# A change to a kernel

A Trainium2 kernel in raw Bass. Each change is traced through the code before it is run; then its result is given, and at the end why.

## The inputs

From the reference program:

~~~python
D_MODEL = 1024
BATCH = 1
SEQ = 512
DEPTH = 1
DEC_BATCH = 1
DEC_SEQ = 64
PAST_LEN = 256
CHUNK = 64
D_CONV = D_MODEL
CONV_A_WIDTH = 3
N_HEADS = 8
HEAD_K = 128
HEAD_V = 128
KEY_DIM = N_HEADS * HEAD_K
VAL_DIM = N_HEADS * HEAD_V
QKV_DIM = 2 * KEY_DIM + VAL_DIM
CONV_B_WIDTH = 4
D_FF = 4 * D_MODEL
N_ADA = 6
EPS = 1e-6
IN_SPLITS = (D_CONV, D_CONV, D_CONV, KEY_DIM, KEY_DIM, VAL_DIM, VAL_DIM, N_HEADS, N_HEADS, D_MODEL, D_MODEL)
D_IN = sum(IN_SPLITS)
kernel_name = 'hybrid_shortconv_gdn_stream_step'
_drawn_inputs = setup_inputs
def setup_inputs(seed: int = 0) -> dict:
    key = jax.random.key(seed)
    ks = jax.random.split(key, 32)
    nrm = lambda k, shape, s: jax.random.normal(k, shape, jnp.float32) * s
    L = DEPTH
    dt = jnp.exp(jax.random.uniform(ks[20], (L, N_HEADS), jnp.float32, np.log(1e-3), np.log(1e-1)))
    return {
        'x_prompt': nrm(ks[0], (BATCH, SEQ, D_MODEL), 1.0),
        'x_sample': nrm(ks[1], (DEC_BATCH, DEC_SEQ, D_MODEL), 1.0),
        'cache_conv_a': nrm(ks[2], (L, DEC_BATCH, CONV_A_WIDTH - 1, D_CONV), 1.0),
        'cache_conv_qkv': nrm(ks[3], (L, DEC_BATCH, CONV_B_WIDTH - 1, QKV_DIM), 1.0),
        'state_delta': nrm(ks[4], (L, DEC_BATCH, N_HEADS, HEAD_K, HEAD_V), 0.1),
        'c_prompt': nrm(ks[5], (BATCH, D_MODEL), 1.0),
        'c_sample': nrm(ks[6], (DEC_BATCH, D_MODEL), 1.0),
        'ada_w': nrm(ks[7], (L, D_MODEL, N_ADA * D_MODEL), D_MODEL ** -0.5),
        'ada_b': nrm(ks[8], (L, N_ADA * D_MODEL), 0.02),
        'norm1_g': 1.0 + nrm(ks[9], (L, D_MODEL), 0.02),
        'norm2_g': 1.0 + nrm(ks[10], (L, D_MODEL), 0.02),
        'w_in': nrm(ks[11], (L, D_MODEL, D_IN), D_MODEL ** -0.5),
        'conv_a_w': nrm(ks[12], (L, CONV_A_WIDTH, D_CONV), CONV_A_WIDTH ** -0.5),
        'conv_qkv_w': nrm(ks[13], (L, CONV_B_WIDTH, QKV_DIM), CONV_B_WIDTH ** -0.5),
        'a_log': jnp.log(jax.random.uniform(ks[14], (L, N_HEADS), jnp.float32, 1.0, 16.0)),
        'dt_bias': dt + jnp.log(-jnp.expm1(-dt)),
        'out_norm_g': 1.0 + nrm(ks[15], (L, HEAD_V), 0.02),
        'w_a_out': nrm(ks[16], (L, D_CONV, D_MODEL), D_CONV ** -0.5),
        'w_b_out': nrm(ks[17], (L, VAL_DIM, D_MODEL), VAL_DIM ** -0.5),
        'w_o': nrm(ks[18], (L, D_MODEL, D_MODEL), D_MODEL ** -0.5),
        'w_ff1': nrm(ks[19], (L, D_MODEL, D_FF), D_MODEL ** -0.5),
        'w_ff2': nrm(ks[21], (L, D_FF, D_MODEL), D_FF ** -0.5),
        'final_ada_w': nrm(ks[22], (D_MODEL, 2 * D_MODEL), D_MODEL ** -0.5),
        'final_ada_b': nrm(ks[23], (2 * D_MODEL,), 0.02),
        'final_norm_g': 1.0 + nrm(ks[24], (D_MODEL,), 0.02),
    }
def setup_inputs(seed=0):
    import zlib
    import numpy as np
    out = dict(_drawn_inputs(seed))
    spreads = {}
    factors = {'norm2_g': 4.569,
     'out_norm_g': 22.59,
     'final_norm_g': 28.458,
     'final_ada_b': 3.03,
     'cache_conv_a': 5.16}
    for name, (base, spread) in spreads.items():
        noise = np.random.default_rng([zlib.crc32(name.encode()), seed]).standard_normal(out[name].shape)
        drawn = base * np.exp(spread * noise) if base else spread * noise
        out[name] = __import__('jax').numpy.asarray(drawn.astype(out[name].dtype))
    for name, factor in factors.items():
        out[name] = (out[name] * factor).astype(out[name].dtype)
    return out
~~~

## The kernel

This version passes the check below. Parts that the changes do not touch are left out, as marked.

~~~python
import concourse.bass as bass
from concourse import mybir
from concourse.bass import ds
F32 = mybir.dt.float32
F32R = mybir.dt.float32r
ALU = mybir.AluOpType
ACT = mybir.ActivationFunctionType
P = 128
D = 1024
KT = D // P
TP, TS = 512, 64
T = TP + TS
# ... lines 13 to 19 left out
NEXP = LEVELS - 1
# ... lines 21 to 24 left out
N_QKV, N_MIX, N_TAIL, N_WA, N_WB, N_WO, N_FF = 0, 24, 56, 72, 80, 88, 96
N_ALL = 160
# ... lines 27 to 36 left out
class Chain:
    def __init__(self, eng, sem):
        self.eng, self.sem, self.n, self.base = eng, sem, 0, 0
    def link(self, ins):
        ins.then_inc(self.sem, 1)
        self.n += 1
        self.wait()
    def wait(self):
        self.eng.wait_ge(self.sem, self.base + self.n)
    def note(self, ins):
        ins.then_inc(self.sem, 1)
        self.n += 1
# ... lines 49 to 56 left out
def build(nc, t_in, t_out):
    SB0 = -(-nc.sbuf_base // 32) * 32
    cur = [SB0]
    def sb(name, shape, dt=F32, at=None):
        size = 4
        for s in shape[1:]:
            size *= s
        size = -(-size // 32) * 32
        if at is None:
            at = cur[0]
            cur[0] += size
        return nc.alloc_sbuf_tensor_at(name, shape, dt, offset=at)
    def region(size):
        at = cur[0]
# ... lines 71 to 74 left out
    xT = sb("xT", [P, KT, T], at=r_x)
# ... lines 76 to 78 left out
    w_hi = sb("w_hi", [P, SLOT, KT, P], F32R)
    w_lo = sb("w_lo", [P, SLOT, KT, P], F32R)
    r_q, r_k, r_v, r_u = region(TILE8), region(TILE8), region(TILE8), region(TILE8)
    qkv = sb("qkv", [P, NQKV, T], at=r_q)
    Q, K, V = qkv[:, 0:8, :], qkv[:, 8:16, :], qkv[:, 16:24, :]
    U = sb("U", [P, KT, T], at=r_u)
    b_hi = sb("b_hi", [P, KT, T], F32R, at=r_u)
    b_lo = sb("b_lo", [P, KT, T], F32R, at=r_v)
    f_hi = [sb("f0_hi", [P, KT, T], F32R, at=r_q), sb("f1_hi", [P, KT, T], F32R, at=r_v)]
# ... lines 88 to 95 stand in the diff
    neg = sb("neg", [P, CH])
    lvl = sb("lvl", [P, LEVELS, CH])
    vecs = sb("vecs", [P, NVEC])
    mod = sb("mod", [P, 4, 16, 2])
    scales = sb("scales", [P, 3, KT, 2])
    rows = sb("rows", [P, T])
    r_rows = cur[0] - T * 4
    c_act = sb("c_act", [P, KT, 2])
    mrow_l = sb("mrow_l", [P, 512], at=r_rows)
    tokv = sb("tokv", [P, NCH, 12])
    tails = sb("tails", [P, 2, (WB - 1) * NQKV + (WA - 1) * KT])
    bias = sb("bias", [P, 8])
    o_ss = sb("o_ss", [P, 8])
    r_xp = region(2 * 584 * 4)
    xp = sb("xp", [P, 2, 584], at=r_xp)
    r_acc = region(2 * 584 * 4)
    acc = sb("acc", [P, 2, 584], at=r_acc)
    r_ds = cur[0]
# ... lines 114 to 126 left out
    decs = sb("decs", [P, 2, HP, CH], at=r_ds + 10240)
    dec, decb = decs[:, 0], decs[:, 1]
    p1 = sb("p1", [P, HP, CH], at=r_ds + 11264)
    at_ = sb("at", [P, HP, CH], at=r_ds + 12288)
    qkt = sb("qkt", [P, HP, CH], at=r_ds + 13312)
    nb = sb("nb", [P, 3, HP, CH], at=r_ds + 14336)
    mm = sb("mm", [P, 2, HP, CH], at=r_ds + 17408)
    egs = sb("egs", [P, 2, H, CH], at=r_ds + 19456)
    eg, kbe = egs[:, 0], egs[:, 1]
    kdt = sb("kdt", [P, HP, P], at=r_ds + 23552)
    vb = sb("vb", [P, HP, P], at=r_ds + 25600)
    o_tok = sb("o_tok", [P, HP, P], at=r_ds + 25600)
    o_sq = sb("o_sq", [P, P], at=r_ds + 12288)
    st = sb("st", [P, H, P], at=r_ds + 27648)
    AS, FIN0 = 3, 3
    ada_w = sb("ada_w", [P, AS, 2 * D], at=r_ds)
    fin_vu = sb("fin_vu", [P, 4, 2 * D], at=r_v)
# ... lines 144 to 149 stand in the diff
    gp = nc.alloc_psum_tensor("gp", [P, 4, 512], F32)
# ... lines 151 to 156 stand in the diff
    for group in (
            "rows_in x_in ab_in spilled x_back_in gates_spilled decs_in egs_in s_in s_out caches_out "
            "out_done consts zeros_ready pool_ready",
            "dve_own act_own pool_own",
            "h_free fin_full vecs_t vecs_done xt_ready xt_done sq_done ss_all rstd_done t_done hi_split h_ready c_act "
            "ada0_used ada_row_sb ada_t mod_done ada_used ab_hi_done ab_split ab_ready row_a row_v ab_rows "
            "tok_t tok_done",
            "w_hi_done w_lo_done tile_done bank_free",
            "pads_done tails_done acc_free conv_done prod_done u_done prod_free pads_a u_hi u_split",
            "o_free s_done sq_ready ss_ready rkq_done kq_done vc_done dd_done dec_done decb_done kbe_done "
            "tr_ready kkqk_ready at_done tokmul_done nb_done mt_done m0_ready m0_done p1_ready p1_done "
# ... lines 168 to 174 stand in the diff
    raw_full = [nc.alloc_semaphore(f"w_raw_full{i}") for i in range(RAW)]
    ada_full = [nc.alloc_semaphore(f"ada_full{i}") for i in range(8)]
    late_full = [nc.alloc_semaphore(f"late_full{i}") for i in range(AS)]
    A = t_in
    w_in, w_a, w_b, w_o = A["w_in"][0], A["w_a_out"][0], A["w_b_out"][0], A["w_o"][0]
    w_ff1, w_ff2 = A["w_ff1"][0], A["w_ff2"][0]
    def wt(w, col, row=0):
        return w.rearrange("(k p) n -> p k n", p=P)[:, ds(row, KT) if not isinstance(row, int) else slice(row, row + KT),
                                                    ds(col, P)]
    ada_v = A["ada_w"][0].rearrange("(k p) n -> p k n", p=P)
    fin_v = A["final_ada_w"].rearrange("(k p) n -> p k n", p=P)
    def fin_w(k):
# ... lines 187 to 194 stand in the diff
    def _(sp):
        sp.dma_start(x_tok[:, 0:4, :], A["x_prompt"][0].rearrange("(t p) d -> p t d", p=P)).then_inc(S["x_in"], 16)
        sp.dma_start(x_tok[0:TS, 4, :], A["x_sample"][0]).then_inc(S["x_in"], 16)
        def load(n, group, j, src):
            if not (isinstance(group, int) and group == 0):
                value = whole(sp, n - 3)
                sp.wait_ge(S["zeros_ready"], 1)
                sp.wait_ge(S["w_lo_done"], value)
            sp.dma_start(w_raw[:, j, :, :], src).then_inc(raw_full[j], 16)
        for k in range(KT):
            sp.dma_start(ada0_w[:, k, :], ada_v[:, k, 0:2 * D]).then_inc(ada_full[k], 16)
        for j in range(4):
            load(j, 0, j, wt(w_in, C_QKV + j * P))
        sp.wait_ge(S["xt_done"], KT)
        sp.dma_start(x_spill, xT[:, :, :]).then_inc(S["spilled"], 16)
        with sp.Fori(1, NQKV // 4) as i:
            for j in range(4):
                load(4 * i + j, i, j, wt(w_in, C_QKV + j * P + i * (4 * P)))
        sp.wait_ge(S["ab_rows"], 1)
        sp.wait_ge(S["row_a"], 3)
# ... lines 215 to 222 left out
        sp.wait_ge(S["gates_spilled"], 96)
        def gates(c, first=False):
            if not first:
                value = whole(sp, c * NEXP)
                sp.wait_ge(S["zeros_ready"], 1)
                sp.wait_ge(S["m_done"], value)
# ... lines 229 to 232 left out
            value = whole(sp, c + 1)
            sp.wait_ge(S["zeros_ready"], 1)
            sp.wait_ge(S["s_done"], value)
            src = gate_e[ds(c, 1)].rearrange("o q h i -> o (q h i)").to_broadcast([P, 2 * H * CH])
            sp.dma_start(egs[:, :, :, :].rearrange("p q h i -> p (q h i)"), src).then_inc(S["egs_in"], 16)
# ... lines 238 to 248 left out
        with sp.Fori(1, KT // 2) as i:
            for j, c in enumerate((C_Z, C_GB, C_Z + P, C_GB + P)):
                load(N_TAIL + 4 * i + j, i + 14, j, wt(w_in, c + i * (2 * P)))
        def group8(n0, w, col=0, row=0):
            with sp.Fori(0, 2) as i:
                for j in range(4):
                    load(n0 + 4 * i + j, i + n0 // 4, j, wt(w, col + j * P + i * (4 * P), row))
        group8(N_WA, w_a)
        group8(N_WB, w_b)
        sp.wait_ge(S["spilled"], 16)
        sp.wait_ge(S["og_split"], 1 + KT)
        sp.dma_start(x_back[:, :, :], x_spill).then_inc(S["x_back_in"], 16)
        group8(N_WO, w_o)
        group8(N_FF, w_ff1)
        for q in range(3):
# ... lines 264 to 273 stand in the diff
    @block.gpsimd
    def _(pool):
        ch = Chain(pool, S["pool_own"])
        ch.note(pool.memset(ones[:, :], 1.0))
        ch.note(pool.memset(ident[:, :], 0.0))
        ch.note(pool.memset(id64[:, :], 0.0))
        ch.note(pool.memset(neg[:, :], 0.0))
        ch.note(pool.memset(lvl[:, :, :], 0.0))
        ch.note(pool.memset(rows[:, :], 0.0))
        ch.note(pool.memset(bias[:, :], 0.0))
        ch.link(pool.memset(ab_raw[:, :, :], 0.0))
        ch.link(pool.affine_select(out=ident[:, :], in_=ident[:, :], compare_op=ALU.not_equal, fill=1.0, base=0,
                                   pattern=[[-1, P]], channel_multiplier=1))
        pool.memset(bias[:, 2:3], EPS).then_inc(S["consts"], 1)
        pool.memset(bias[:, 3:4], -0.5 * 4.852030263919617).then_inc(S["consts"], 1)
        pool.memset(acc[:, 1, 576:584], 0.0).then_inc(S["zeros_ready"], 1)
# ... lines 290 to 292 left out
        with nc.allow_non_contiguous_dma(reason="16 columns"):
            pool.dma_start(ab_raw[:, :, 0:8], v[:, :, C_AB:C_AB + 8]).then_inc(S["ab_in"], 16)
            pool.dma_start(ab_raw[:, :, 32:40], v[:, :, C_AB + 8:C_AB + 16]).then_inc(S["ab_in"], 16)
            pool.dma_start(bias[0:H, 0:1], A["dt_bias"].rearrange("l h -> h l")).then_inc(S["ab_in"], 16)
            pool.dma_start(bias[0:H, 1:2], A["a_log"].rearrange("l h -> h l")).then_inc(S["ab_in"], 16)
# ... lines 298 to 300 left out
        pool.memset(o_ss[:, 3:4], 0.0).then_inc(S["tmp_free"], 2)
        pool.memset(o_ss[:, 4:5], 0.0).then_inc(S["og_split"], 1)
        pool.memset(o_ss[:, 5:6], 0.0).then_inc(S["prod_free"], 1)
        pool.memset(o_ss[:, 7:8], 0.0).then_inc(S["bank_free"], 2)
        pool.wait_ge(S["bank_free"], 2)
# ... lines 306 to 328 left out
        def conv_edges(i):
            for b in range(2):
                n = 2 * i + b
                pool.wait_ge(S["acc_free"], n + 1)
                pool.tensor_copy(xp[:, b, 515:518], cache_v[:, n, :]).then_inc(S["pads_done"], 1)
                pool.wait_ge(S["bank_free"], n + 1 + 2)
                pool.tensor_copy(tails_v[:, 0, n, :], xp[:, b, 512:515])
                pool.tensor_copy(tails_v[:, 1, n, :], xp[:, b, 579:582]).then_inc(S["tails_done"], 1)
        def chunk_squares(c):
            cols = ds(c * CH, CH) if not isinstance(c, int) else slice(c * CH, c * CH + CH)
            pool.tensor_tensor(sq[:, 0], K[:, :, cols], K[:, :, cols], ALU.mult).then_inc(S["sq_ready"], 1)
            pool.tensor_tensor(sq[:, 1], Q[:, :, cols], Q[:, :, cols], ALU.mult).then_inc(S["sq_ready"], 1)
# ... lines 341 to 351 left out
        def pads(i):
            value = whole(pool, i + 1)
            pool.wait_ge(S["vecs_done"], 1)
            pool.wait_ge(S["prod_free"], value)
            pool.memset(acc[:, 0, 0:2], 0.0)
            pool.tensor_copy(acc[:, 0, 514:516], cache_a[:, i, :]).then_inc(S["pads_a"], 1)
        def tails_of(i):
            pool.wait_ge(S["prod_done"], i + 1)
            pool.tensor_copy(tails_a[:, 0, i, :], acc[:, 0, 512:514])
            pool.tensor_copy(tails_a[:, 1, i, :], acc[:, 0, 578:580]).then_inc(S["tails_done"], 1)
        def chunk_values(c):
# ... lines 363 to 366 left out
            pool.tensor_tensor(vc[:, 0:H:2, :], V[:, 1:H:2, cols], one, ALU.mult).then_inc(S["vc_done"], 1)
        def chunk_blocks(c):
            pool.wait_ge(S["at_done"], c + 1)
            for l in range(LEVELS):
# ... lines 371 to 375 left out
                pool.tensor_tensor(nb[:, l % 3], at_[:, :, :], m, ALU.mult).then_inc(S["nb_done"], 1)
# ... lines 377 to 387 left out
        pool.dma_start(t_out["s_p"][0, 0].rearrange("h k v -> k h v"), st[:, :, :]).then_inc(S["s_out"], 16)
        pool.wait_ge(S["s_out"], 16)
        pool.dma_start(st[:, :, :], A["state_delta"][0, 0].rearrange("h k v -> k h v")).then_inc(S["s_in"], 16)
        chunk_blocks(KT)
        pool.wait_ge(S["s_done"], NCH + 1)
        pool.dma_start(t_out["s_s"][0, 0].rearrange("h k v -> k h v"), st[:, :, :]).then_inc(S["s_out"], 16)
        def ada_load(m):
            if m >= AS:
                pool.wait_ge(S["ada_used"], m - AS + 1)
            r, k = 1 + m // KT, m % KT
            src = ada_v[:, k, 2 * D * r:2 * D * (r + 1)] if r < 3 else fin_v[:, k, :]
            pool.dma_start(ada_w[:, m % AS, :], src).then_inc(late_full[m % AS], 16)
        pool.wait_ge(S["o_free"], NCH + 1)
        for m in range(2 * KT + FIN0):
            ada_load(m)
        pool.wait_ge(S["tile_done"], N_WO)
# ... lines 404 to 409 stand in the diff
            pool.dma_start(t_out[cb][0, 0].rearrange("j (n p) -> (j n) p", p=P), tail_rows[g][0:nb_, :])\
# ... lines 411 to 416 stand in the diff
        def products(n, b, hi, lo, ready=None, start=0, k0=0, k1=KT, freed=None):
            if k0 == 0:
                pe.wait_ge(S["w_lo_done"], n + 1)
                pe.wait_ge(S["bank_free"], n + 1)
            for k in range(k0, k1):
                if ready:
                    pe.wait_ge(S[ready], start + k + 1)
                for wp, ap in ((w_hi, hi), (w_hi, lo), (w_lo, hi)):
                    for h in range(2):
                        last = T_.matmul(gp[:, 2 * b + h, 0:HALF], wp[:, b, k, :],
                                         ap[:, k, h * HALF:(h + 1) * HALF],
                                         start=(k == 0 and wp is w_hi and ap is hi),
                                         stop=(k == KT - 1 and wp is w_lo))
                if freed and k < KT - 1:
                    last.then_inc(S[freed], 1)
            if k1 == KT:
                last.then_inc(S["tile_done"], 1)
        def two_products(n, hi, lo, ready, start, also=None, lag=4):
            for step in range(KT + lag):
# ... lines 436 to 439 left out
                for b, k in ((0, step), (1, step - lag)):
                    if not 0 <= k < KT:
                        continue
                    if k == 0:
                        pe.wait_ge(S["w_lo_done"], n + b + 1)
                        pe.wait_ge(S["bank_free"], n + b + 1)
# ... lines 446 to 453 left out
        def ada_first(k):
            if k == 0:
                pe.wait_ge(S["c_act"], 1)
                pe.wait_ge(S["ada_row_sb"], 1)
# ... lines 458 to 464 left out
        def sums(f, name, a, b, n=0):
# ... lines 466 to 469 left out
            last.then_inc(S["ss_all"], 1)
# ... lines 471 to 492 left out
        def ada_columns(bank, src, n):
            pe.wait_ge(S["ada_row_sb"], n)
# ... lines 495 to 499 left out
        pe.wait_ge(S["mod_done"], 1)
# ... lines 501 to 550 left out
        def first_inverse(c):
            value = whole(pe, c + 1)
            pe.wait_ge(S["pool_ready"], 1)
            pe.wait_ge(S["mt_done"], value)
# ... lines 555 to 558 left out
        def step_p(c, l):
            block_of = whole(pe, c * LEVELS + l + 1)
            sem, value = (S["m0_done"], c + 1) if l == 1 else (S["m_done"], c * NEXP + l - 1)
            value = whole(pe, value)
            pe.wait_ge(S["pool_ready"], 1)
            pe.wait_ge(S["nb_done"], block_of)
            pe.wait_ge(sem, value)
# ... lines 566 to 569 left out
        def step_x(c, l):
            if l == 1:
                pe.wait_ge(S["at_done"], c + 1)
            value = whole(pe, c * NEXP + l)
            pe.wait_ge(S["pool_ready"], 1)
            pe.wait_ge(S["p1_done"], value)
# ... lines 576 to 580 left out
        def s_product(c):
            value = whole(pe, c + 1)
            pe.wait_ge(S["pool_ready"], 1)
            pe.wait_ge(S["kbe_done"], value)
            pe.wait_ge(S["s_done"], value)
            pe.wait_ge(S["tokmul_done"], value)
# ... lines 587 to 591 left out
            pe.wait_ge(S["qd_done"], value)
            for p, hp, h, b, o in heads:
                T_.matmul(B1[b, hp * P:(hp + 1) * P], qd[:, h, :], st[:, h, :], start=(hp == 0), stop=False,
                          skip_group_check=True)
        def v_product(c):
            value, inverse = whole(pe, c + 1), whole(pe, (c + 1) * NEXP)
            pe.wait_ge(S["pool_ready"], 1)
            pe.wait_ge(S["m_done"], inverse)
            pe.wait_ge(S["rhs_done"], value)
# ... lines 601 to 603 left out
        def o_product(c):
            value = whole(pe, c + 1)
            pe.wait_ge(S["pool_ready"], 1)
            pe.wait_ge(S["vn_done"], value)
# ... lines 608 to 669 left out
        def ada_late(r, k):
            m = KT * (r - 1) + k
            if k == 0:
                pe.wait_ge(S["ada_row_sb"], 2 * r + 1)
# ... lines 674 to 682 left out
            last.then_inc(S["ada_used"], 1)
# ... lines 684 to 689 left out
        def total(m):
            pe.wait_ge(S["added"], (m + 1) * (KT - 2))
            for b in range(2):
                if b:
                    if m == 0:
                        ada_late(3, 0)
                    pe.wait_ge(S["squared"], (m + 1) * KT)
                for h, bank in enumerate((B0, B1)):
                    last = T_.matmul(bank[:, 0:HALF], ones[:, :], acc[:, b, h * HALF:(h + 1) * HALF],
                                     start=(b == 0), stop=(b == 1))
            last.then_inc(S["ss_all"], 1)
# ... lines 701 to 704 left out
        group8(N_WA, a_hi, a_lo, "u_split", 0)
        for k in range(KT):
            products(N_WB + k, k % 2, b_hi, b_lo, "og_split", 1)
            ada_late(2, k)
        for n in range(N_WO, N_WO + KT):
            products(n, n % 2, a_hi, a_lo, "y_split", 0)
            if n == N_WO + 1:
                ada_columns(B3, mrow_l, 6)
        total(0)
        for k in range(1, KT - 1):
            ada_late(3, k)
        two_products(N_FF, a_hi, a_lo, "h_ready", KT, lag=0)
        ada_late(3, KT - 1)
        for k in range(2, KT):
            products(N_FF + k, k % 2, a_hi, a_lo)
        for q in range(3):
            group8(N_FF + 8 + 16 * q, a_hi, a_lo)
# ... lines 722 to 745 stand in the diff
        ch = Chain(act, S["act_own"])
        def w_split(n, group, j):
            act.wait_ge(raw_full[j], 16 * (group + 1))
            AC(w_hi[:, j % 2, :, :], w_raw[:, j, :, :], ACT.Copy).then_inc(S["w_hi_done"], 1)
        def bank(b):
            return gp[:, 2 * b:2 * b + 2, 0:HALF]
        def halves(t):
            return t.rearrange("p (h c) -> p h c", h=2)
# ... lines 754 to 756 left out
        row("c_p", A["c_prompt"].rearrange("b (n p) -> (b n) p", p=P))
        row("c_s", A["c_sample"].rearrange("b (n p) -> (b n) p", p=P))
        row("conv_qkv_w", A["conv_qkv_w"][0].rearrange("j (n p) -> (j n) p", p=P))
        row("conv_a_w", A["conv_a_w"][0].rearrange("j (n p) -> (j n) p", p=P))
        row("norm1_g", A["norm1_g"].rearrange("l (n p) -> (l n) p", p=P))
        row("cache_qkv", A["cache_conv_qkv"][0, 0].rearrange("j (n p) -> (j n) p", p=P))
# ... lines 763 to 769 left out
        for f in range(KT):
# ... lines 771 to 778 left out
            if f >= 2:
                act.wait_ge(S["ss_all"], f - 1)
            AC(acc[:, b, 0:T], xT[:, f, :], ACT.Square).then_inc(S["sq_done"], 1)
        def ln_exp():
            act.preload_act_table_set("natural_log_exp_and_others")
        def rstd(out, banks, name, n, scale):
            act.wait_ge(S[name], n)
            for h, bk in enumerate(banks):
                ch.note(AC(out[:, h * HALF:(h + 1) * HALF], bk[:, 0:HALF], ACT.Ln, bias=bias[:, 2:3], scale=scale))
            ch.wait()
            return AC(out[:, :], out[:, :], ACT.Exp, scale=-0.5)
        act.wait_ge(S["ab_in"], 64)
        AC(ab_hi[:, :, :], ab_raw[:, :, :], ACT.Copy).then_inc(S["ab_hi_done"], 1)
        ln_exp()
        rstd(rstd1[:, :], (B0, B3), "ss_all", KT, 1.0 / D).then_inc(S["rstd_done"], 1)
        def ada_rows(bk, dst, n, r):
            act.wait_ge(S["ada0_used"] if r == 0 else S["ada_used"], n)
            AC(dst[:, :], bk[:, :], ACT.Copy).then_inc(S["ada_row_sb"], 1)
        ada_rows(B1, mrow, KT, 0)
        w_split(0, 0, 0)
        def modulated(k, r, b0):
            act.wait_ge(S["mod_done"], (1, 3)[k])
            for f in range(KT):
                act.wait_ge(S["t_done"], k * KT + f + 1)
                t = norm_buf[f % 4]
                ch.link(AC(t[:, 0:TP], t[:, 0:TP], ACT.Identity, scale=scales[:, k, f, 0:1],
                           bias=mod[:, r, b0 + f, 0:1]))
                AC(a_hi[:, f, :], t, ACT.Copy).then_inc(S["hi_split"], 1)
# ... lines 807 to 809 left out
        def gates(part):
# ... lines 811 to 816 left out
            elif part == 1:
# ... lines 818 to 822 left out
                AC(bias[0:H, 5:6], bias[0:H, 4:5], ACT.Copy, scale=-1.0).then_inc(S["row_a"], 1)
            elif part == 2:
# ... lines 825 to 828 left out
                AC(row_e[0:H, :], rows[0:H, :], ACT.Exp).then_inc(S["row_a"], 1)
                AC(rows[64:64 + H, :], row_g[0:H, :], ACT.Exp).then_inc(S["row_a"], 1)
        def qkv_in(n, group, j):
# ... lines 832 to 836 left out
            AC(xp[:, b, 6 + TP:6 + T], gp[:, 2 * b + 1, TP - HALF:HALF], ACT.Copy).then_inc(S["bank_free"], 1)
            w_split(n + 2, group + (j + 2) // 4, (j + 2) % 4)
        def qkv_out(n, b):
            act.wait_ge(S["conv_done"], n + 1)
            AC(qkv[:, n, 0:TP], acc[:, b, 0:TP], ACT.Silu)
            AC(qkv[:, n, TP:T], acc[:, b, TP + 3:T + 3], ACT.Silu).then_inc(S["acc_free"], 1)
# ... lines 843 to 847 left out
        def chunk_norms(c):
# ... lines 849 to 851 left out
            ch.wait()
            AC(sq[:, 0], sq[:, 0], ACT.Exp, scale=-0.5)
            AC(sq[:, 1], sq[:, 1], ACT.Exp, scale=-0.5, bias=bias[:, 3:4]).then_inc(S["rkq_done"], 1)
# ... lines 855 to 866 left out
        def free(n, group, j):
            w_split(n + 2, group + (j + 2) // 4, (j + 2) % 4)
        def evac(n, b, out, func=ACT.Copy, scale=1.0, also=None, value=0):
            act.wait_ge(S["tile_done"], n + 1)
            if also:
                act.wait_ge(S[also], value)
            AC(halves(out), bank(b), func, scale=scale).then_inc(S["bank_free"], 1)
        def chunk_decay(c):
            act.wait_ge(S["dd_done"], c + 1)
            AC(dec, dec, ACT.Exp).then_inc(S["dec_done"], 1)
        def step_copy(c, l):
            act.wait_ge(S["p1_ready"], c * NEXP + l)
            AC(p1[:, :, :], B3[:, 0:HP * CH].rearrange("p (h i) -> p h i", h=HP), ACT.Copy).then_inc(S["p1_done"], 1)
        def chunk_out(c):
            act.wait_ge(S["vn_ready"], c + 1)
            AC(vn[:, :, :], B3.rearrange("p (h v) -> p h v", h=HP), ACT.Copy).then_inc(S["vn_done"], 1)
# ... lines 883 to 886 left out
            AC(o_ss[:, HP:2 * HP], o_ss[:, HP:2 * HP], ACT.Exp, scale=-0.5).then_inc(S["o_rstd"], 1)
            act.wait_ge(S["o_turned"], c + 1)
            AC(Q[:, :, ds(c * CH, CH)], B0.rearrange("p (h i) -> p h i", h=H), ACT.Copy).then_inc(S["o_free"], 1)
# ... lines 890 to 923 left out
        for t in range(2):
            act.wait_ge(S["bank_free"], N_TAIL + 4 + 2)
# ... lines 926 to 928 left out
        def u_split(t):
            if t < KT - 1:
                act.wait_ge(S["h_free"], t + 1)
            else:
                act.wait_ge(S["tile_done"], N_WA)
            AC(a_hi[:, t, :], U[:, t, :], ACT.Copy).then_inc(S["u_hi"], 1)
        def tail4(i, last=False):
# ... lines 936 to 952 left out
        def og_hi(t, e):
            act.wait_ge(S["og_done"], t + 1)
            AC(b_hi[:, t, :], og[e][:, :], ACT.Copy).then_inc(S["og_hi"], 1)
        ln_exp()
        act.wait_ge(S["u_split"], KT)
        with act.Fori(0, 2) as i:
            for j in range(4):
                n, b = N_WA + 4 * i + j, j % 2
                evac(n, b, xp[:, b, 0:T], scale=0.5, also="tmp_free", value=4 * i + j + 1)
                free(n, 18 + i, j)
                if j % 2 == 1:
                    og_hi(4 * i + j - 1, 0)
                    og_hi(4 * i + j, 1)
        with act.Fori(0, 2) as i:
            for j in range(4):
                n, b = N_WB + 4 * i + j, j % 2
                evac(n, b, xp[:, b, 0:T], scale=0.5, also="tmp_free", value=8 + 4 * i + j + 1)
                free(n, 20 + i, j)
# ... lines 971 to 976 stand in the diff
                act.wait_ge(S["added"], m * (KT - 2) + t - 1)
            AC(acc[:, min(t, 1), 0:T], xT[:, t, :], ACT.Square).then_inc(S["squared"], 1)
        act.wait_ge(S["y_split"], KT)
        for t in range(KT):
            n, b = N_WO + t, t % 2
            evac(n, b, xp[:, b, 0:T], also="tmp_free", value=16 + t + 1)
            squared(t, n, 0)
            free(n, 22 + t // 4, t % 4)
        rstd(rstd2[:, :], (B0, B1), "ss_all", KT + 1, 1.0 / D).then_inc(S["rstd_done"], 1)
        modulated(1, 1, KT)
        def ff1(q, n0):
            with act.Fori(0, 2) as i:
                for j in range(4):
                    n, b, t = n0 + 4 * i + j, j % 2, 4 * i + j
                    evac(n, b, xp[:, b, 0:T], also="tmp_free", value=n - N_WA + 1)
                    free(n, n0 // 4 + i, j)
                    act.wait_ge(S["tmp_free"], n - N_WA + 3)
                    AC(f_hi[q % 2][:, t, :], acc[:, b, 0:T], ACT.Copy).then_inc(S["f_hi_done"], 1)
        def ff2(q, n0):
            with act.Fori(0, 2) as i:
                for j in range(4):
                    n, b = n0 + 4 * i + j, j % 2
                    evac(n, b, xp[:, b, 0:T], also="tmp_free", value=n - N_WA + 1)
                    free(n, n0 // 4 + i, j)
        ff1(0, N_FF)
        ada_rows(B2, mrow_l, 3 * KT, 3)
# ... lines 1003 to 1035 stand in the diff
        TT, TS_, STT = V_.tensor_tensor, V_.tensor_scalar, V_.scalar_tensor_tensor
        ch = Chain(dve, S["dve_own"])
        GR = ((0, slice(0, TP)), (1, slice(TP, T)))
        def lo_split(n, j):
            dve.wait_ge(S["w_hi_done"], n + 1)
            TT(w_lo[:, j % 2, :, :], w_raw[:, j, :, :], w_hi[:, j % 2, :, :].bitcast(F32), ALU.subtract)\
                .then_inc(S["w_lo_done"], 1)
        for f in range(KT):
            b = f % 2
            if f == 4:
                dve.wait_ge(S["vecs_t"], 1)
                V_.tensor_copy(vecs[:, :], B2[:, 0:NVEC]).then_inc(S["vecs_done"], 1)
                dve.wait_ge(S["vecs_done"], 1)
                V_.memset(B1, 0.0).then_inc(S["ada_row_sb"], 1)
            dve.wait_ge(S["xt_ready"], f + 1)
            V_.tensor_copy(xT[:, f, 0:TP], gp[:, 2 * b, 0:TP])
            V_.tensor_copy(xT[:, f, TP:T], gp[:, 2 * b + 1, 0:TS]).then_inc(S["xt_done"], 1)
# ... lines 1053 to 1064 left out
        TT(ab_lo[:, :, :], ab_raw[:, :, :], ab_hi[:, :, :].bitcast(F32), ALU.subtract).then_inc(S["ab_split"], 1)
# ... lines 1066 to 1069 left out
        def sample(k, f):
            r, b0 = ((0, 0), (1, KT))[k]
            t = norm_buf[f % 4][:, TP:T]
            TS_(t, t, scales[:, k, f, 1:2], mod[:, r, b0 + f, 1:2], ALU.mult, ALU.add).then_inc(S["t_done"], 1)
# ... lines 1074 to 1086 left out
        dve.wait_ge(S["rstd_done"], 1)
# ... lines 1088 to 1090 left out
        scale_of(0, 0, KT, "norm1_g").then_inc(S["mod_done"], 1)
        dve.wait_ge(S["mod_done"], 1)
# ... lines 1093 to 1097 left out
        def gates(part):
            if part == 1:
# ... lines 1100 to 1103 left out
                TS_(row_g[0:H, :], ab_sp[0:H, :], bias[0:H, 5:6], None, ALU.mult).then_inc(S["row_v"], 1)
                dve.wait_ge(S["row_v"], 1)
                ch.wait()
# ... lines 1107 to 1110 left out
            elif part == 2:
                dve.wait_ge(S["row_a"], 2)
                TT(rows[96:96 + H, :], row_e[0:H, :], row_b[0:H, :], ALU.mult).then_inc(S["ab_rows"], 1)
# ... lines 1114 to 1116 left out
        def conv(n, j, last=False):
            b = j % 2
            dve.wait_ge(S["bank_free"], n + 1 + 2)
# ... lines 1120 to 1136 left out
        V_.memset(st[:, :, :], 0.0).then_inc(S["s_done"], 1)
# ... lines 1138 to 1142 left out
        def chunk_scaled(c):
# ... lines 1144 to 1146 left out
            TT(kq[:, 1], Q[:, :, cols], sq[:, 1], ALU.mult).then_inc(S["kq_done"], 1)
# ... lines 1148 to 1157 left out
        V_.memset(bias[:, 7:8], 0.0).then_inc(S["u_done"], 1)
# ... lines 1159 to 1166 left out
        def chunk_beta(c):
            dve.wait_ge(S["dec_done"], c + 1)
            TT(decb, dec, decb, ALU.mult).then_inc(S["decb_done"], 1)
            dve.wait_ge(S["kq_done"], c + 1)
            dve.wait_ge(S["egs_in"], 16 * (c + 1))
            TT(kbe, kq[:, 0], kbe, ALU.mult).then_inc(S["kbe_done"], 1)
        both = dp[:, 2:4, 0:HP * CH].rearrange("p g (h i) -> p g h i", h=HP)
        def chunk_tokens(c):
            dve.wait_ge(S["tr_ready"], c + 1)
            TT(qd[:, :, :], kq[:, 1], eg, ALU.mult).then_inc(S["qd_done"], 1)
# ... lines 1177 to 1180 left out
            TT(qkt[:, :, :], v[:, :, 1, :], dec, ALU.mult).then_inc(S["at_done"], 1)
# ... lines 1182 to 1184 left out
            TT(mm[:, 0], nb[:, 0], id64[:, :].unsqueeze(1).to_broadcast([P, HP, CH]), ALU.add).then_inc(S["mt_done"], 1)
            TT(vb[:, :, :], v_v, tok(c, 1, P), ALU.mult).then_inc(S["tokmul_done"], 1)
            dve.wait_ge(S["m0_ready"], c + 1)
            V_.tensor_copy(mm[:, :], both).then_inc(S["m0_done"], 1)
# ... lines 1189 to 1200 left out
        def o_scaled(c):
            dve.wait_ge(S["o_rstd"], c + 1)
            TT(o_tok[:, :, :], B1.rearrange("p (h v) -> p h v", h=HP),
               o_ss[:, HP:2 * HP].unsqueeze(2).to_broadcast([P, HP, P]), ALU.mult).then_inc(S["o_normed"], 1)
# ... lines 1205 to 1216 left out
        with dve.Fori(0, KT) as i:
# ... lines 1218 to 1225 left out
            dve.wait_ge(S["bank_free"], n0 + 1 + 3)
# ... lines 1227 to 1229 left out
            TT(acc[:, 0, 4 + TP:4 + T], xp[:, 0, TP:T], xp[:, 1, TP:T], ALU.mult).then_inc(S["prod_done"], 1)
# ... lines 1231 to 1242 left out
            dve.wait_ge(S["bank_free"], n0 + 2 + 3)
            dve.wait_ge(S["prod_free"], i + 2)
            TT(U[:, i, 0:TP], acc[:, 1, 0:TP], xp[:, 0, 0:TP], ALU.mult)
            TT(U[:, i, TP:T], acc[:, 1, TP + 2:T + 2], xp[:, 0, TP:T], ALU.mult).then_inc(S["u_done"], 1)
# ... lines 1247 to 1264 left out
        V_.memset(B2, 0.0).then_inc(S["ada_row_sb"], 1)
# ... lines 1266 to 1268 left out
        for j in range(3):
            lo_split(N_WA - 4 + j + 2, (j + 2) % 4)
            if j == 2:
                columns(1, B3, "ada_b", 16).then_inc(S["mod_done"], 1)
        for t in range(KT):
            dve.wait_ge(S["u_hi"], t + 1)
            TT(a_lo[:, t, :], U[:, t, :], a_hi[:, t, :].bitcast(F32), ALU.subtract).then_inc(S["u_split"], 1)
# ... lines 1276 to 1279 left out
        with dve.Fori(0, 2) as i:
            for j in range(4):
                t, b = 4 * i + j, j % 2
                n = N_WA + t
                dve.wait_ge(S["bank_free"], n + 1 + 2)
                STT(xT[:, t, :], xT[:, t, :], 1.0, xp[:, b, 0:T], ALU.add, ALU.mult).then_inc(S["tmp_free"], 1)
# ... lines 1286 to 1296 left out
        V_.memset(B2, 0.0).then_inc(S["ada_row_sb"], 1)
        with dve.Fori(0, 2) as i:
            for j in range(4):
                t, b = 4 * i + j, j % 2
                n = N_WB + t
                dve.wait_ge(S["bank_free"], n + 1 + 2)
                ins = STT(acc[:, b, 0:T], K[:, t, :], 1.0, xp[:, b, 0:T], ALU.add, ALU.mult)
                ins.then_inc(S["tmp_free"], 1)
                dve.wait_ge(S["tmp_free"], 2 + KT + t + 1)
                TT(acc[:, b, 0:T], acc[:, b, 0:T], xT[:, t, :], ALU.add).then_inc(S["y_done"], 1)
                lo_split(n + 2, (j + 2) % 4)
                dve.wait_ge(S["y_hi"], t + 1)
                TT(a_lo[:, t, :], acc[:, b, 0:T], a_hi[:, t, :].bitcast(F32), ALU.subtract).then_inc(S["y_split"], 1)
        dve.wait_ge(S["mod_done"], 2)
        dve.wait_ge(S["x_back_in"], 16)
        def add_square(t, m):
            if 0 < t < KT - 1:
                dve.wait_ge(S["squared"], KT * m + t + 1)
                TT(acc[:, 0, 0:T], acc[:, 0, 0:T], acc[:, 1, 0:T], ALU.add).then_inc(S["added"], 1)
                dve.wait_ge(S["added"], m * (KT - 2) + t)
        for t in range(KT):
            n, b = N_WO + t, t % 2
            dve.wait_ge(S["bank_free"], n + 1 + 2)
            for g, c in GR:
                last = STT(xT[:, t, c], xp[:, b, c], mod[:, 1, t, g:g + 1], x_back[:, t, c], ALU.mult, ALU.add)
            last.then_inc(S["tmp_free"], 1)
            add_square(t, 0)
            lo_split(n + 2, (n + 2) % 4)
            if t == 2:
                ch.link(columns(2, B3, "ada_b", 32))
                scale_of(1, 2, 0, "norm2_g").then_inc(S["mod_done"], 1)
                dve.wait_ge(S["mod_done"], 3)
                V_.memset(B2, 0.0).then_inc(S["ada_row_sb"], 1)
        dve.wait_ge(S["rstd_done"], 2)
        dve.wait_ge(S["tmp_free"], 2 + 3 * KT)
# ... lines 1332 to 1335 left out
        def ff1(q, n0):
            with dve.Fori(0, 2) as i:
                for j in range(4):
                    n, b, t = n0 + 4 * i + j, j % 2, 4 * i + j
                    dve.wait_ge(S["bank_free"], n + 1 + 2)
                    STT(acc[:, b, 0:T], xp[:, b, 0:T], 0.0, xp[:, b, 0:T], ALU.max, ALU.mult).then_inc(S["tmp_free"], 1)
                    lo_split(n + 2, (j + 2) % 4)
                    dve.wait_ge(S["f_hi_done"], KT * q + t + 1)
                    TT(f_lo[q % 2][:, t, :], acc[:, b, 0:T], f_hi[q % 2][:, t, :].bitcast(F32), ALU.subtract)\
                        .then_inc(S["f_split"], 1)
# ... lines 1346 to 1351 left out
        def ff2(q, n0):
            with dve.Fori(0, 2) as i:
                for j in range(4):
                    n, b, t = n0 + 4 * i + j, j % 2, 4 * i + j
                    dve.wait_ge(S["bank_free"], n + 1 + 2)
                    add_residual(t, b).then_inc(S["tmp_free"], 1)
                    lo_split(n + 2, (j + 2) % 4)
        ff1(0, N_FF)
        for q in range(3):
            ff1(q + 1, N_FF + 8 + 16 * q)
            if q == 0:
                ch.link(columns(3, B3, "final_b", 0))
                scale_of(2, 3, KT, "final_g").then_inc(S["mod_done"], 1)
            ff2(q, N_FF + 16 + 16 * q)
        for t in range(KT):
            n, b = N_ALL - KT + t, t % 2
            dve.wait_ge(S["bank_free"], n + 1 + 2)
            add_residual(t, b).then_inc(S["tmp_free"], 1)
# ... lines 1370 to 1392 stand in the diff
        "w_a_out", "w_b_out", "w_o", "w_ff1", "w_ff2", "final_ada_w", "final_ada_b", "final_norm_g"]
_OUTS = [("y_p", (1, TP, D)), ("y_s", (1, TS, D)),
         ("ca_p", (1, 1, WA - 1, D)), ("cq_p", (1, 1, WB - 1, 3 * D)), ("s_p", (1, 1, H, P, P)),
         ("ca_s", (1, 1, WA - 1, D)), ("cq_s", (1, 1, WB - 1, 3 * D)), ("s_s", (1, 1, H, P, P))]
def kernel(**inputs):
    import numpy as _np
    import concourse.bacc as _bacc
    from concourse import mybir as _mybir
    from concourse.bass_utils import run_bass_kernel_spmd as _run
    nc = _bacc.Bacc("TRN2", target_bir_lowering=False, num_devices=1)
    arrays, t_in, t_out = {}, {}, {}
    for name in _INS:
        a = _np.ascontiguousarray(inputs[name])
        arrays[f"in_{name}"] = a
        t_in[name] = nc.dram_tensor(f"in_{name}", a.shape, _mybir.dt.from_np(a.dtype), kind="ExternalInput").ap()
    for name, shape in _OUTS:
        t_out[name] = nc.dram_tensor(f"out_{name}", shape, _mybir.dt.float32, kind="ExternalOutput").ap()
# ... lines 1410 to 1412 left out
~~~

## The check

Each version is built for the chip and then run in the instruction-level simulator with its race detector on. The run must end, and the outputs must be finite and agree with the reference within bounds. A version can fail by a data race, a semaphore race, a deadlock, NaN or inf, wrong values, a read of memory that it has not written, or a refusal by the build. The simulator fills memory that was never written with NaN and refuses most reads of bytes that still belong to an earlier tile.

## Change 1, to the kernel above

~~~diff
--- before.py
+++ after.py
@@ -88,8 +88,8 @@
     f_lo = [sb("f0_lo", [P, KT, T], F32R, at=r_k), sb("f1_lo", [P, KT, T], F32R, at=r_u)]
     ada0_w = sb("ada0_w", [P, KT, 2 * D], at=r_q)
     x_back = sb("x_back", [P, KT, T], at=r_q)
-    y_fm = sb("y_fm", [P, KT, T], at=r_q)
-    y_tok = sb("y_tok", [P, 5, D], at=r_k)
+    z_tok = sb("z_tok", [P, 4, D], at=r_k)
+    z_smp = sb("z_smp", [P, D], at=r_q)
     ident = sb("ident", [P, P])
     ones = sb("ones", [P, P])
     id64 = sb("id64", [P, CH])
@@ -144,6 +144,10 @@
     fin_k = sb("fin_k", [P, 2 * D], at=r_k)
     og = [sb("og_0", [P, T], at=r_rows), sb("og_1", [P, T], at=r_ds + 29184)]
     rstd2 = sb("rstd2", [P, T], at=r_ds + 24576)
+    shift = sb("shift", [P, 2, D], at=r_ds)
+    final_b = sb("final_b", [P, D], at=r_ds + 8192)
+    diag = sb("diag", [P, 2, KT, P], at=r_ds + 12288)
+    rstd3 = sb("rstd3", [P, 5], at=r_ds + 20480)
     tail_rows = [sb(f"tail_rows{g}", [P, P], at=r_ds + 29184 + 512 * g) for g in range(2)]
     assert r_ds + 32512 <= nc.sbuf_usable_end, (r_ds + 32512, nc.sbuf_usable_end)
     norm_buf = [xp[:, 0, 0:T], xp[:, 1, 0:T], acc[:, 0, 0:T], acc[:, 1, 0:T]]
@@ -151,6 +155,7 @@
     dp = nc.alloc_psum_tensor("dp", [P, 4, 512], F32)
     B0, B1, B2, B3 = (dp[:, i, :] for i in range(4))
     x_spill = nc.dram_tensor("x_spill", [P, KT, T], F32, kind="Internal").ap()
+    shift_row = nc.dram_tensor("shift_row", [2, D], F32, kind="Internal").ap()
     gate_e = nc.dram_tensor("gate_e", [NCH, 2, H, CH], F32, kind="Internal").ap()
     gate_g = nc.dram_tensor("gate_g", [NCH, 2, 2, HP, CH], F32, kind="Internal").ap()
     S = {}
@@ -168,7 +173,8 @@
             "x_ready m_done ks_ready rhs_done vn_ready vn_done qd_done o_ready o_rstd o_normed o_turned "
             "ds_ready",
             "tmp_free og_done og_hi og_split y_done y_hi y_split squared added f_hi_done f_split",
-            "y_norm yo_done yo_done_v yt_ready yt_done yt_done_v tail_t tail_sb",
+            "shift_out shift_in shift_done diag_done sq_ready3 tot_done rstd3_done z_ready z_free z_done y_half y_act "
+            "y_vec y_pool tail_t tail_sb",
     ):
         for name in group.split():
             S[name] = nc.alloc_semaphore(name)
@@ -187,8 +193,6 @@
         return fin_k[:, :] if k == FIN0 else fin_vu[:, k - FIN0 - 1, :]
     def vec(name, j=0):
         return vecs[:, VEC[name][0] + j:VEC[name][0] + j + 1]
-    Y_ACT = 5
-    OUT = (slice(0, 256), slice(256, TP), slice(TP, T))
     block = nc.Block()
     block.__enter__()
     @block.sync
@@ -264,10 +268,14 @@
             group8(N_FF + 8 + 16 * q, w_ff1, (q + 1) * D)
             group8(N_FF + 16 + 16 * q, w_ff2, 0, q * KT)
         group8(N_ALL - 8, w_ff2, 0, 3 * KT)
-        for t in range(5):
-            sp.wait_ge(S[("yt_done", "yt_done_v")[t % 2]], t // 2 + 1)
-            dst = t_out["y_p"][0][t * P:(t + 1) * P, :] if t < 4 else t_out["y_s"][0]
-            sp.dma_start(dst, y_tok[0:P if t < 4 else TS, t, :]).then_inc(S["out_done"], 16)
+        for t in range(3):
+            sp.wait_ge(S["y_vec"], t + 1)
+            sp.dma_start(t_out["y_p"][0][t * P:(t + 1) * P, :], z_tok[:, t, :]).then_inc(S["out_done"], 16)
+        sp.wait_ge(S["y_pool"], 1)
+        sp.dma_start(t_out["y_s"][0], z_smp[0:TS, :]).then_inc(S["out_done"], 16)
+        sp.wait_ge(S["y_pool"], 2)
+        sp.wait_ge(S["y_vec"], 4)
+        sp.dma_start(t_out["y_p"][0][3 * P:4 * P, :], z_tok[:, 3, :]).then_inc(S["out_done"], 16)
         sp.wait_ge(S["out_done"], 80)
         sp.wait_ge(S["caches_out"], 64)
         sp.wait_ge(S["s_out"], 32)
@@ -404,6 +412,25 @@
         pool.wait_ge(S["tmp_free"], 2 + 2 * KT)
         for k in range(FIN0, KT):
             pool.dma_start(fin_w(k), fin_v[:, k, :]).then_inc(S["fin_full"], 16)
+        pool.wait_ge(S["ada_row_sb"], 8)
+        for e in range(2):
+            for j in range(2):
+                pool.dma_start(shift_row[e:e + 1, 512 * j:512 * j + 512], mrow_l[32 * j + e:32 * j + e + 1, :])\
+                    .then_inc(S["shift_out"], 16)
+        pool.wait_ge(S["ada_used"], 3 * KT)
+        pool.dma_start(final_b[:, :], A["final_ada_b"][0:D].rearrange("(o d) -> o d", o=1).to_broadcast([P, D]))\
+            .then_inc(S["shift_in"], 16)
+        pool.wait_ge(S["shift_out"], 64)
+        for e in range(2):
+            pool.dma_start(shift[:, e, :], shift_row[e:e + 1, :].to_broadcast([P, D])).then_inc(S["shift_in"], 16)
+        pool.wait_ge(S["shift_in"], 48)
+        for e in range(2):
+            pool.tensor_tensor(shift[:, e, :], shift[:, e, :], final_b[:, :], ALU.add).then_inc(S["shift_done"], 1)
+        pool.wait_ge(S["mod_done"], 4)
+        for f in range(KT):
+            for e in range(2):
+                pool.tensor_scalar(diag[:, e, f, :], ident[:, :], scales[:, 2, f, e:e + 1], None, ALU.mult)\
+                    .then_inc(S["diag_done"], 1)
         pool.wait_ge(S["tail_sb"], 2)
         nb_, na_ = (WB - 1) * NQKV, (WA - 1) * KT
         for g, (cb, ca) in enumerate((("cq_p", "ca_p"), ("cq_s", "ca_s"))):
@@ -411,6 +438,11 @@
                 .then_inc(S["caches_out"], 16)
             pool.dma_start(t_out[ca][0, 0].rearrange("j (n p) -> (j n) p", p=P), tail_rows[g][nb_:nb_ + na_, :])\
                 .then_inc(S["caches_out"], 16)
+        pool.wait_ge(S["shift_done"], 2)
+        pool.wait_ge(S["y_act"], 1)
+        pool.tensor_tensor(z_smp[0:TS, :], z_smp[0:TS, :], shift[0:TS, 1, :], ALU.add).then_inc(S["y_pool"], 1)
+        pool.wait_ge(S["y_act"], 2)
+        pool.tensor_tensor(z_tok[:, 3, 512:D], z_tok[:, 3, 512:D], shift[:, 0, 512:D], ALU.add).then_inc(S["y_pool"], 1)
     @block.tensor
     def _(pe):
         T_ = nc.tensor
@@ -722,24 +754,41 @@
             if q == 0:
                 ada_columns(B3, mrow_l, 8)
             group8(N_FF + 16 + 16 * q, f_hi[q % 2], f_lo[q % 2], "f_split", KT * q)
-        for n in range(N_ALL - KT, N_ALL):
-            products(n, n % 2, f_hi[1], f_lo[1], "f_split", KT * 3)
-        total(1)
+        def to_tokens(f):
+            pe.wait_ge(S["tmp_free"], 2 + 10 * KT + f + 1)
+            pe.wait_ge(S["diag_done"], 2 * KT)
+            if f >= 2:
+                pe.wait_ge(S["z_free"], f - 1)
+            for t in range(4):
+                T_.matmul(dp[:, f % 2, t * P:(t + 1) * P], xT[:, f, t * P:(t + 1) * P], diag[:, 0, f, :],
+                          start=True, stop=True)
+            T_.matmul(dp[0:TS, 2 + f % 2, 0:P], xT[:, f, TP:T], diag[:, 1, f, :], start=True, stop=True)\
+                .then_inc(S["z_ready"], 1)
+        def square_sums(b):
+            for t in range(5):
+                rows_n = P if t < 4 else TS
+                last = T_.matmul(gp[0:rows_n, 0, t:t + 1], acc[:, b, t * P:t * P + rows_n], ones[:, 0:1],
+                                 start=(b == 0 and t == 0), stop=(b == 1), skip_group_check=True)
+            last.then_inc(S["tot_done"], 1)
         nt = (WB - 1) * NQKV + (WA - 1) * KT
         pe.wait_ge(S["mod_done"], 4)
         pe.wait_ge(S["tails_done"], 2 + NQKV + KT)
         for g in range(2):
             T_.transpose(dp[0:nt, 2 + g, 0:P], tails[:, g, :], ident[:, :]).then_inc(S["tail_t"], 1)
-        for t in range(5):
-            rows_n = P if t < 4 else TS
-            pe.wait_ge(S["yo_done"], Y_ACT * (min(t // 2, 2) + 1))
-            pe.wait_ge(S["yo_done_v"], (KT - Y_ACT) * (min(t // 2, 2) + 1))
-            if t >= 2:
-                pe.wait_ge(S[("yt_done", "yt_done_v")[t % 2]], t // 2)
-            for f in range(KT):
-                last = T_.transpose(gp[0:rows_n, 2 * (t % 2) + f // 4, (f % 4) * P:(f % 4 + 1) * P],
-                                    y_fm[:, f, t * P:t * P + rows_n], ident[:, :])
-            last.then_inc(S["yt_ready"], 1)
+        for n in range(N_ALL - KT, N_ALL):
+            products(n, n % 2, f_hi[1], f_lo[1], "f_split", KT * 3)
+            f = n - N_ALL + KT - 1
+            if f >= 1:
+                if f == 1:
+                    pe.wait_ge(S["tail_sb"], 2)
+                    to_tokens(0)
+                to_tokens(f)
+        pe.wait_ge(S["added"], 2 * (KT - 2))
+        pe.wait_ge(S["bank_free"], N_ALL + 1)
+        square_sums(0)
+        to_tokens(KT - 1)
+        pe.wait_ge(S["squared"], 2 * KT)
+        square_sums(1)
     @block.scalar
     def _(act):
         AC = nc.scalar.activation
@@ -971,6 +1020,11 @@
                 act.wait_ge(S["y_done"], 4 * i + j + 1)
                 AC(a_hi[:, 4 * i + j, :], acc[:, b, 0:T], ACT.Copy).then_inc(S["y_hi"], 1)
         ada_rows(B2, mrow_l, 2 * KT, 2)
+        def z_out(f):
+            act.wait_ge(S["z_ready"], f + 1)
+            c = slice(f * P, f * P + P)
+            AC(z_tok[:, :, c], dp[:, f % 2, :].rearrange("p (t j) -> p t j", t=4), ACT.Copy)
+            AC(z_smp[0:TS, c], dp[0:TS, 2 + f % 2, 0:P], ACT.Copy).then_inc(S["z_free"], 1)
         def squared(t, n, m):
             act.wait_ge(S["tmp_free"], n - N_WA + 3)
             if t >= 2:
@@ -1003,33 +1057,29 @@
         for q in range(3):
             ff1(q + 1, N_FF + 8 + 16 * q)
             ff2(q, N_FF + 16 + 16 * q)
-        for t in range(KT):
-            n, b = N_ALL - KT + t, t % 2
-            evac(n, b, xp[:, b, 0:T], also="tmp_free", value=n - N_WA + 1)
-            squared(t, n, 1)
-            if n + 2 < N_ALL:
-                free(n, n // 4, n % 4)
-        rstd(rstd2[:, :], (B0, B1), "ss_all", KT + 2, 1.0 / D).then_inc(S["rstd_done"], 1)
         for g in range(2):
             nt = (WB - 1) * NQKV + (WA - 1) * KT
             act.wait_ge(S["tail_t"], g + 1)
             AC(tail_rows[g][0:nt, :], dp[0:nt, 2 + g, 0:P], ACT.Copy).then_inc(S["tail_sb"], 1)
-        def y_affine(g, c):
-            for f in range(Y_ACT):
-                if f % 4 == 0:
-                    act.wait_ge(S["y_norm"], 2 * g + f // 4 + 1)
-                s_ = int(c.start >= TP)
-                AC(y_fm[:, f, c], y_fm[:, f, c], ACT.Identity, scale=scales[:, 2, f, s_:s_ + 1],
-                   bias=mod[:, 3, f, s_:s_ + 1]).then_inc(S["yo_done"], 1)
-        y_affine(0, OUT[0])
-        y_affine(1, OUT[1])
-        for t in range(0, 5, 2):
-            if t == 2:
-                y_affine(2, OUT[2])
-            rn = P if t < 4 else TS
-            act.wait_ge(S["yt_ready"], t + 1)
-            AC(y_tok[0:rn, t, :].rearrange("p (h c) -> p h c", h=2), gp[0:rn, 2 * (t % 2):2 * (t % 2) + 2, :], ACT.Copy)\
-                .then_inc(S["yt_done"], 1)
+        for t in range(KT):
+            n, b = N_ALL - KT + t, t % 2
+            evac(n, b, xp[:, b, 0:T], also="tmp_free", value=n - N_WA + 1)
+            if t:
+                z_out(t - 1)
+            squared(t, n, 1)
+            if n + 2 < N_ALL:
+                free(n, n // 4, n % 4)
+        act.wait_ge(S["tot_done"], 2)
+        ch.note(AC(rstd3[:, 0:4], gp[:, 0, 0:4], ACT.Ln, bias=bias[:, 2:3], scale=1.0 / D))
+        ch.note(AC(rstd3[0:TS, 4:5], gp[0:TS, 0, 4:5], ACT.Ln, bias=bias[0:TS, 2:3], scale=1.0 / D))
+        ch.wait()
+        ch.note(AC(rstd3[:, 0:4], rstd3[:, 0:4], ACT.Exp, scale=-0.5))
+        AC(rstd3[0:TS, 4:5], rstd3[0:TS, 4:5], ACT.Exp, scale=-0.5).then_inc(S["rstd3_done"], 1)
+        ch.wait()
+        act.wait_ge(S["rstd3_done"], 1)
+        act.wait_ge(S["z_done"], 1)
+        AC(z_smp[0:TS, :], z_smp[0:TS, :], ACT.Copy, scale=rstd3[0:TS, 4:5]).then_inc(S["y_act"], 1)
+        AC(z_tok[:, 3, 512:D], z_tok[:, 3, 512:D], ACT.Copy, scale=rstd3[:, 3:4]).then_inc(S["y_act"], 1)
     @block.vector
     def _(dve):
         V_ = nc.vector
@@ -1370,23 +1420,18 @@
             add_square(t, 1)
             if n + 2 < N_ALL:
                 lo_split(n + 2, (n + 2) % 4)
-        dve.wait_ge(S["rstd_done"], 3)
-        dve.wait_ge(S["tmp_free"], 2 + 11 * KT)
-        for g, c in enumerate(OUT):
-            for q in range(2):
-                f = slice(4 * q, 4 * q + 4)
-                w = c.stop - c.start
-                TT(y_fm[:, f, c], xT[:, f, c], rstd2[:, c].unsqueeze(1).to_broadcast([P, 4, w]), ALU.mult)\
-                    .then_inc(S["y_norm"], 1)
-            dve.wait_ge(S["y_norm"], 2 * g + 2)
-            s_ = int(c.start >= TP)
-            for f in range(Y_ACT, KT):
-                TS_(y_fm[:, f, c], y_fm[:, f, c], scales[:, 2, f, s_:s_ + 1], mod[:, 3, f, s_:s_ + 1],
-                    ALU.mult, ALU.add).then_inc(S["yo_done_v"], 1)
-        for t in range(1, 5, 2):
-            dve.wait_ge(S["yt_ready"], t + 1)
-            V_.tensor_copy(y_tok[:, t, :].rearrange("p (h c) -> p h c", h=2), gp[:, 2:4, :])\
-                .then_inc(S["yt_done_v"], 1)
+        dve.wait_ge(S["z_ready"], KT)
+        c = slice((KT - 1) * P, D)
+        dve.wait_ge(S["z_free"], KT - 1)
+        V_.tensor_copy(z_smp[0:TS, c], dp[0:TS, 2 + (KT - 1) % 2, 0:P])
+        V_.tensor_copy(z_tok[:, :, c], dp[:, (KT - 1) % 2, :].rearrange("p (t j) -> p t j", t=4)).then_inc(S["z_done"], 1)
+        dve.wait_ge(S["z_done"], 1)
+        dve.wait_ge(S["rstd3_done"], 1)
+        dve.wait_ge(S["shift_done"], 2)
+        for t in range(4):
+            c = slice(0, D if t < 3 else 512)
+            STT(z_tok[:, t, c], z_tok[:, t, c], rstd3[:, t:t + 1], shift[:, 0, c], ALU.mult, ALU.add)\
+                .then_inc(S["y_vec"], 1)
     block.__exit__(None, None, None)
 _INS = ["x_prompt", "x_sample", "cache_conv_a", "cache_conv_qkv", "state_delta", "c_prompt", "c_sample", "ada_w",
         "ada_b", "norm1_g", "norm2_g", "w_in", "conv_a_w", "conv_qkv_w", "a_log", "dt_bias", "out_norm_g",
~~~

### Trace

1. Hunks in order.
 - Aliases: `y_fm`, `y_tok` go. `z_tok` [P,4,1024] sits at `r_k`, `z_smp` [P,1024] at `r_q`.
 - New tiles from `r_ds`: `shift` 0..8192, `final_b` 8192..12288, `diag` 12288..20480, `rstd3` 20480..20500. DRAM gains `shift_row`.
 - Semaphores: six leave, fourteen come.
 - SP: output DMAs wait on `y_vec` and `y_pool`.
 - Pool: builds `shift` and `diag`, and finishes two output pieces.
 - PE: tail transposes move earlier; `to_tokens` and `square_sums` replace `total(1)` and the transposes.
 - ACT: `z_out`, tails earlier, `rstd3`, two scalings.
 - DVE: copies block 7 and does four STTs.

2. Space and semaphores. `z_tok` is 16384 bytes in a region of 8·576·4 = 18432; `z_smp` is 4096. The `r_ds` tiles end at 20500, below the asserted 32512. The printed semaphores come to roughly 135, against the 256 on the core, of which some are reserved. Both close.

3. Is `r_ds` still in use? `ada_w` covers 0..24576 in three slots. `pool.wait_ge(S["ada_used"], 3 * KT)` asks for 24. `ada_late` increments once each for r=1,2,3 and k=0..7, which is 24, so every slot has been read. The last `ada_load` is m=18, consumed before that. `rstd2` begins at 24576, outside the new tiles. ACT writes `rstd3` after its own wait for `ada_used` 24 in `ada_rows(B2, mrow_l, 3 * KT, 3)`. Closed.

4. Shift row. `ada_row_sb` counts: memset B1 1, ada_rows 2, then memset and rows pairs 4, 6, 8. Value 8 is the final ada row in `mrow_l`. Four DMAs of 16 give `shift_out` 64, waited in full before `shift_row` is read. `shift_in` gets 16+16+16 = 48, waited in full, so no partial count is relied on. `mrow_l` has no later printed writer. Which partitions hold which 512 columns depends on lines 674-682, left out; the whole-bank memset and [P,512] shape fit `32 * j + e`. The half is right: `scale_of(2, 3, KT, ...)` takes scale from column KT on, and the old affine took shift from `mod[:, 3, f]`, f<8. `final_ada_b[0:D]` matches.

5. Diagonal. `mod_done` reaches 4 at `scale_of(2, 3, KT, "final_g")`, which writes `scales[:, 2]`. Sixteen Pool ops give `diag_done` 16 = 2·KT. Operands are all SBUF, legal for Pool. Can Pool block? It waits for ACT's row, then DVE's `mod_done` 4 after `ff1(1)`; neither needs Pool's new work. The `fin_full` loads precede these waits.

6. Tail move. PE waits `mod_done` 4 (DVE has read B3) and had waited `ada_row_sb` 8 (ACT has read B2), then writes B2 and B3. ACT copies after `tail_t` 1 and 2, just after `ff2(2)`. Tile 152 needs nothing ACT does later than `ff2(2)`: its `bank_free` 153 comes from tile 150. `to_tokens(0)` waits `tail_sb` 2 before touching B2. Closed.

7. Does `tmp_free` match? N_WA=72, so tile n leaves 2+(n-72)+1. Tile 152+f leaves 2+80+f+1, exactly `2 + 10 * KT + f + 1`. The value read is the final `xT[:, f]`.

8. First trips, looking for a cycle. t=0: ACT evacuates 152 (`bank_free` 155), squares it after `tmp_free` 83, splits w_hi of 154; DVE splits w_lo of 154. PE does 152, 153, then 154 (needs `bank_free` 155), then `to_tokens(0)`. t=1: ACT evacuates 153 and waits `z_ready` 1. PE reaches that with tile 154's product, whose weights were made at t=0. DVE adds residual 153 (`tmp_free` 84), then waits `squared` 10, which ACT does after `z_out(0)`. PE needs only 84 for `to_tokens(1)`. No cycle.

9. Middle trip t=3. ACT evacuates 155 and waits `z_ready` 3. PE runs 155 with w_lo 156 (w_hi from ACT t=1's `free(153)`), then `to_tokens(2)` with `tmp_free` 85 and `z_free` 1 from `z_out(0)`. `squared(3)` waits `added` 8, from add_square(2). Last trip t=7: evac 159, `z_out(6)`: `to_tokens(6)` waits `tmp_free` 89 (tile 158) and `z_free` 5. All are met before `squared(7)`.

10. PSUM banks. `to_tokens(f)` uses dp[f%2] and dp[2+f%2]; `z_free` ≥ f-1 means `z_out(f-2)`, the previous user of both, is done. Its first ACT instruction carries no increment, but the Trainium skill's PSUM page gives ScalarE a strict FIFO queue and the second copy carries the increment, as in `qkv_out`. Four `start=True` groups share one bank, but each is one complete matmul, so clearing bits harms no partial sum.

11. Does `square_sums(0)` hit a live bank? It writes gp bank 0, last used by tile 158. `bank_free` 161 = 158+3 means it was evacuated; ACT may be reading tile 159 in banks 2 and 3. The start at t=0 covers 128 rows, so bits of bank 0 clear in all quadrants. Columns 1..4 then overwrite, and b=1 accumulates: the idiom on the Trainium skill's PSUM page. `to_tokens(7)` in between touches only dp.

12. Sum inputs. `added` 12 makes `acc[:, 0]` the sum of squares 0..6. `squared` 16 covers `acc[:, 1]` for 7. `lhsT` = acc tokens with ones[:,0:1] gives a per-token column, matching `rstd3[:, t]`. ACT waits `tot_done` 2 before reading bank 0.

13. The product `xT[:, f, tokens].T @ diag` is token-major x times scale. Times rstd, plus shift, equals the old affine. Is `z_tok` over live bytes? f_lo[0] was last read by PE in `ff2(2)`; `z_ready` comes from later PE work. `z_smp` over f_hi[0] closes likewise. The last tiles read f_hi[1] and f_lo[1] at `r_v`, `r_u`.

14. Block 7. DVE waits `z_ready` 8 and `z_free` 7, copies banks 3 and 1, increments `z_done`, and waits on it itself. ACT's scalings read ACT's own earlier writes: is that RAW ordered? ACT waits `z_done` 1, which follows DVE's wait for `z_free` 7, ACT's own completions. Closed. ACT never copies block 7, so `z_free` stops at 7.

15. `rstd3`: the two Ln are noted and waited before Exp. The first Exp is noted and waited; the second is waited through `rstd3_done`. Rows 64.. of column 4 are never written, and only `[0:TS, 4:5]` is read. A [P,1] scale is an ACTIVATE operand by the Trainium skill's ScalarE page.

16. Outputs. DVE writes all of t=0..2 and half of t=3; ACT then Pool write the other half, disjoint. Pool waits `shift_done` 2 and `y_act` 1, 2. SP takes tile 3 after `y_pool` 2 and `y_vec` 4. Five DMAs give 80.

17. Weighing. No fault was found. The riskiest new access is the reuse of gp bank 0 for the sums and of dp banks alongside the products, closed by `pe.wait_ge(S["bank_free"], N_ALL + 1)` and `z_free` ≥ f-1. What remains open is the hidden row layout behind `mrow_l`. The forecast is that the version passes.

Verdict before the run: it passes the check (chance of passing: 88 in 100).

### Result

The version passed the check. It also gave the right result on a Trainium2 chip.

## Why change 1 passed

A near version failed with a data race:

~~~text
PsumBankConflict: PSUM bank conflict (core 0): Activation READ(dp) and the earlier PE WRITE(dp) both use PSUM bank 6, partitions 0-31, and nothing orders them: the earlier instruction is PE instruction #9453 and engine Activation is only synchronized with PE instructions through #9448.
Prior Instruction I-6972 :  PE Matmult out=[dt.float32@dp_set+1152:[[2048, 64], [1, 128]]] in=[dt.float32@diag_123_set+1152:[[2048, 128], [1, 128]], dt.float32@xT_49_set+1088:[[4608, 128], [1, 64]]] start_tensor_calc=True stop_tensor_calc=True tile_size=(128, 64) tile_position=(0, 0)  update:S[z_ready]++1
[cut]
~~~

From that version to this one (the hunks that bear on the fault; 3 others are left out):

~~~diff
--- before.py
+++ after.py
@@ -763,10 +763,10 @@
                 T_.matmul(dp[:, f % 2, t * P:(t + 1) * P], xT[:, f, t * P:(t + 1) * P], diag[:, 0, f, :],
                           start=True, stop=True)
-            T_.matmul(dp[0:TS, 2, (f % 2) * P:(f % 2 + 1) * P], xT[:, f, TP:T], diag[:, 1, f, :], start=True, stop=True)\
+            T_.matmul(dp[0:TS, 2 + f % 2, 0:P], xT[:, f, TP:T], diag[:, 1, f, :], start=True, stop=True)\
                 .then_inc(S["z_ready"], 1)
         def square_sums(b):
             for t in range(5):
                 rows_n = P if t < 4 else TS
-                last = T_.matmul(dp[0:rows_n, 3, t:t + 1], acc[:, b, t * P:t * P + rows_n], ones[:, 0:1],
+                last = T_.matmul(gp[0:rows_n, 0, t:t + 1], acc[:, b, t * P:t * P + rows_n], ones[:, 0:1],
                                  start=(b == 0 and t == 0), stop=(b == 1), skip_group_check=True)
             last.then_inc(S["tot_done"], 1)
@@ -1024,5 +1025,5 @@
             c = slice(f * P, f * P + P)
             AC(z_tok[:, :, c], dp[:, f % 2, :].rearrange("p (t j) -> p t j", t=4), ACT.Copy)
-            AC(z_smp[0:TS, c], dp[0:TS, 2, (f % 2) * P:(f % 2 + 1) * P], ACT.Copy).then_inc(S["z_free"], 1)
+            AC(z_smp[0:TS, c], dp[0:TS, 2 + f % 2, 0:P], ACT.Copy).then_inc(S["z_free"], 1)
         def squared(t, n, m):
             act.wait_ge(S["tmp_free"], n - N_WA + 3)
~~~

The easiest place to break was the overlap of `to_tokens(f + 1)` with ACT's `z_out(f)`. The wait `pe.wait_ge(S["z_free"], f - 1)` only proves `z_out(f - 2)` finished and is skipped for f = 0 and 1, so consecutive blocks must use different banks. The lines `dp[:, f % 2, ...]` and `dp[0:TS, 2 + f % 2, 0:P]` provide that.

The near version alternated only columns for the sample rows, `dp[0:TS, 2, (f % 2) * P:...]`. Its message shows output offset 1152 = 2·512 + 128, `diag` offset 1152 = 1024 + 128 and `xT` offset 1088 = 576 + 512: the sample matmul of f = 1, PE #9453. ACT had waited for PE only through #9448, five matmuls earlier, the f = 0 increment. The read is therefore likely `z_out(0)` in PSUM bank 6, which is `dp` bank 2 behind the four `gp` banks. The columns are disjoint, yet the bank and quadrant are shared. The Trainium skill's PSUM page states that rule: guard by bank and quadrant, not address.

Giving the sample rows `dp` banks 2 and 3 took bank 3 from the square sums, so they moved to `gp` bank 0. There `pe.wait_ge(S["bank_free"], N_ALL + 1)` waits for 161 = 158 + 3, the evacuation of tile 158, that bank's last user.

The trace in hindsight. The forecast was right. Step 10 decided it, pairing `z_free` ≥ f-1 with alternating banks; step 11 closed `gp` bank 0. Step 10 leaned on ScalarE's strict FIFO for the first, unsignalled copy in `z_out`; the Trainium skill calls that queue strict FIFO. Steps 3 and 4 rested partly on left-out lines, the `ada_late` body and the row layout behind `mrow_l`; the right values settle that layout for this kernel. The trace never considered a one-bank layout for the sample rows, the case that the near run shows.

To carry over. When a PSUM hand-off is double-buffered and the wait lets the producer run one block ahead, check that consecutive blocks differ in bank (or quadrant) for every output of the block, the small ones included; alternating columns inside one bank does not separate two engines.
